# A change to a kernel

A Trainium2 kernel in Tile. Each change is traced through the code before it is run; then its result is given, and at the end why.

## The inputs

From the reference program:

~~~python
D_MODEL = 2048
BATCH = 1
SEQ = 256
DEPTH = 1
D_MIX = D_MODEL
D_LRU = D_MIX // 2
D_RET = D_MIX - D_LRU
LRU_BLOCKS = 8
LRU_BLOCK_W = D_LRU // LRU_BLOCKS
CONV_W = 4
LRU_C = 8.0
RET_HEADS = 8
RET_HD = D_RET // RET_HEADS
CHUNK = 128
ROPE_BASE = 10000.0
D_FF = ((8 * D_MODEL + 3 * 256 - 1) // (3 * 256)) * 256
EPS = 1e-6
SPLITS = (D_LRU, 2 * D_LRU, 2 * D_LRU + D_RET, 2 * D_LRU + 2 * D_RET, 2 * D_LRU + 3 * D_RET)
D_IN = 2 * D_LRU + 4 * D_RET
kernel_name = "hymba_rglru_retention_hybrid"
_drawn_inputs = setup_inputs
def setup_inputs(seed: int = 0) -> dict:
    key = jax.random.key(seed)
    ks = jax.random.split(key, 20)
    f32 = jnp.float32
    def nrm(k, shape, scale):
        return jax.random.normal(k, shape, f32) * scale
    u = jax.random.uniform(ks[8], (DEPTH, D_LRU), f32, 0.9, 0.999)
    s = u ** (1.0 / LRU_C)
    lru_lambda = jnp.log(s) - jnp.log1p(-s)
    return {
        "x": nrm(ks[0], (BATCH, SEQ, D_MODEL), 1.0),
        "ln1_w": 1.0 + nrm(ks[1], (DEPTH, D_MODEL), 0.02),
        "w_in": nrm(ks[2], (DEPTH, D_MODEL, D_IN), D_MODEL ** -0.5),
        "conv_w": nrm(ks[3], (DEPTH, CONV_W, D_LRU), CONV_W ** -0.5),
        "conv_b": nrm(ks[4], (DEPTH, D_LRU), 0.01),
        "gate_a_w": nrm(ks[5], (DEPTH, LRU_BLOCKS, LRU_BLOCK_W, LRU_BLOCK_W), LRU_BLOCK_W ** -0.5),
        "gate_a_b": nrm(ks[6], (DEPTH, D_LRU), 0.01),
        "gate_x_w": nrm(ks[7], (DEPTH, LRU_BLOCKS, LRU_BLOCK_W, LRU_BLOCK_W), LRU_BLOCK_W ** -0.5),
        "gate_x_b": nrm(ks[9], (DEPTH, D_LRU), 0.01),
        "lru_lambda": lru_lambda,
        "ret_gn_w": 1.0 + nrm(ks[10], (DEPTH, D_RET), 0.02),
        "w_out": nrm(ks[11], (DEPTH, D_MIX, D_MODEL), D_MIX ** -0.5),
        "ln2_w": 1.0 + nrm(ks[12], (DEPTH, D_MODEL), 0.02),
        "w_ffn_gate": nrm(ks[13], (DEPTH, D_MODEL, D_FF), D_MODEL ** -0.5),
        "w_ffn_up": nrm(ks[14], (DEPTH, D_MODEL, D_FF), D_MODEL ** -0.5),
        "w_ffn_down": nrm(ks[15], (DEPTH, D_FF, D_MODEL), D_FF ** -0.5),
        "final_norm_w": 1.0 + nrm(ks[16], (D_MODEL,), 0.02),
    }
def setup_inputs(seed=0):
    import zlib
    import numpy as np
    out = dict(_drawn_inputs(seed))
    spreads = {}
    factors = {'ln1_w': 2.929,
     'conv_b': 9.048,
     'gate_a_b': 64.0,
     'gate_x_b': 64.0,
     'ret_gn_w': 6.952,
     'ln2_w': 4.275,
     'final_norm_w': 8.456}
    for name, (base, spread) in spreads.items():
        noise = np.random.default_rng([zlib.crc32(name.encode()), seed]).standard_normal(out[name].shape)
        drawn = base * np.exp(spread * noise) if base else spread * noise
        out[name] = __import__('jax').numpy.asarray(drawn.astype(out[name].dtype))
    for name, factor in factors.items():
        out[name] = (out[name] * factor).astype(out[name].dtype)
    return out
~~~

## The kernel

This version passes the check below. Parts that the changes do not touch are left out, as marked.

~~~python
import math
from contextlib import ExitStack
import concourse.bass as bass
import concourse.tile as tile
from concourse import mybir
from concourse._compat import with_exitstack
F32 = mybir.dt.float32
F32R = mybir.dt.float32r
AF = mybir.ActivationFunctionType
ALU = mybir.AluOpType
PSUM = bass.MemoryType.PSUM
P = 128
D = 2048
S = 256
KT = D // P
DFF = 5632
FT = DFF // P
NLRU = 8
NH = 8
EPS = 1e-6
TINY = 1e-30
C_LN1, C_LN2, C_CW, C_CB, C_BA, C_BX, C_LAM, C_GN = 0, 16, 32, 64, 72, 80, 88, 96
N_SMALL = 104
SUMMED = ((), (4, 5), (1, 2, 3)) + ((0, 1, 2, 3),) * 10
SUMMED_OUT, SUMMED_FFN = (4, 5), (0, 1, 2, 3)
PLAIN = ((4, 5, 6, 7, 0, 1, 2, 3),) * 2 + (tuple(range(8)),) * 11
STEPS = ("pppspppspp", "ppspdpspsdp", "pspsdpsdpsdp") + ("psdhsdhsdhsdhp",) * 9 + ("psdpsdpsddp",)
EARLY_DOWN = (0, 1, 2)
SUMMED_DOWN = (9, 12, 15, 17, 19), (5, 7, 9, 11, 13, 15, 17)
ORDER_DOWN = (3, 4, 0, 5, 6, 1, 7, 8, 2) + tuple(range(9, 22)), tuple(range(22))
@with_exitstack
def tile_hymba_layer(ctx: ExitStack, tc: tile.TileContext, A: dict, out: bass.AP):
    nc = tc.nc
    v, act, pool, pe = nc.vector, nc.scalar, nc.gpsimd, nc.tensor
    cpool = ctx.enter_context(tc.tile_pool(name="consts", bufs=1))
    apool = ctx.enter_context(tc.tile_pool(name="acts", bufs=60))
    edge = ctx.enter_context(tc.tile_pool(name="edge", bufs=1, side="right"))
    edge.tile([P, 24], F32, name="edge_pad")
    kept_stack = ctx.enter_context(ExitStack())
    xpool = kept_stack.enter_context(tc.tile_pool(name="resid", bufs=8, side="right"))
    rpool = ctx.enter_context(tc.tile_pool(name="raw", bufs=6))
    wpool = ctx.enter_context(tc.tile_pool(name="split", bufs=4))
    early = ctx.enter_context(ExitStack())
    epool = early.enter_context(tc.tile_pool(name="conv", bufs=2))
    tpool = early.enter_context(tc.tile_pool(name="tmp", bufs=6))
    late, resid = [], [xpool]
    more_raw, more_split, counts = [], [], [0, 0]
    pmm = ctx.enter_context(tc.tile_pool(name="pmm", bufs=4, space=PSUM))
    paux = ctx.enter_context(tc.tile_pool(name="paux", bufs=4, space=PSUM))
    counter = [0]
    def nm(s):
        counter[0] += 1
        return f"{s}_{counter[0]}"
    def act_tile(name, dt=F32):
        return apool.tile([P, 512], dt, tag="act", name=nm(name))
    def res_tile(name, dt=F32):
        return resid[0].tile([P, 512], dt, tag="xh", name=nm(name))
    def split_tiles():
        counts[0] += 1
        n = counts[0] % (4 + len(more_split))
        p = more_split[n - 4] if n >= 4 else wpool
        return [p.tile([P, 1024], F32R, tag=g, name=nm(g)) for g in ("wh", "wl")]
    def raw_tile():
        counts[1] += 1
        p = more_raw[0] if more_raw and counts[1] % 4 == 0 else rpool
        return p.tile([P, 1024], F32, tag="raw", name=nm("raw"))
    def late_tile(name, dt=F32):
        return late[0].tile([P, 512], dt, tag="late", name=nm(name))
    def tmp(name):
        return tpool.tile([P, S], F32, tag="tmp", name=nm(name))
    def bank(name):
        return pmm.tile([P, 512], F32, tag="mm", name=nm(name))
    def aux(name):
        return paux.tile([P, 512], F32, tag="aux", name=nm(name))
    xt = []
    for i in range(KT // 2):
        xt.append(xpool.tile([P, 512], F32, tag="xh", name=f"x_{i}"))
    small = cpool.tile([P, N_SMALL], F32, name="small")
    def xs(k):
        return xt[k // 2][:, (k % 2) * S : (k % 2) * S + S]
    ident = cpool.tile([P, P], F32, name="ident")
    ones = cpool.tile([P, P], F32, name="ones")
    eps_t = cpool.tile([P, 1], F32, name="eps_t")
    v.memset(ones, 1.0)
    v.memset(eps_t, EPS)
    warm = cpool.tile([P, 1], F32, name="warm")
    act.activation(out=warm, in_=eps_t, func=AF.Tanh)
    ps_warm = aux("warm")
    for _ in range(9):
        pe.matmul(ps_warm[:, :P], ones, ones, start=True, stop=True)
    def col(c):
        return small[:, c : c + 1]
    def split(dst_h, dst_l, src):
        act.copy(out=dst_h, in_=src)
        v.tensor_tensor(out=dst_l, in0=src, in1=dst_h.bitcast(F32), op=ALU.subtract)
    class Unit:
        n_loads = 2
        def __init__(self, src, pieces=1, before=None, after=None):
            self.src, self.pieces, self.before, self.after = src, pieces, before, after
            self.h, self.l = [], []
        def load(self, j):
            raw = raw_tile()
            h, l = split_tiles()
            n = 1024 // self.pieces
            for p in range(self.pieces):
                o = p * n
                nc.sync.dma_start(out=raw[:, o : o + n], in_=self.src[:, j * 1024 + o : j * 1024 + o + n])
                if self.before:
                    self.before(j * self.pieces + p)
            for p in range(self.pieces):
                o = p * n
                split(h[:, o : o + n], l[:, o : o + n], raw[:, o : o + n])
                if self.after:
                    self.after(j * self.pieces + p)
            self.h.append(h)
            self.l.append(l)
        def part(self, k, w, c0, cw):
            o = k * w + c0
            j, o = o // 1024, o % 1024
            return self.h[j][:, o : o + cw], self.l[j][:, o : o + cw]
    halfway = []
    program = []
    def mm_fm1(ps, wh, wl, hl, first, last):
        pe.matmul(ps, wh, hl[:, :S], start=first, stop=False)
        pe.matmul(ps, wh, hl[:, S:], start=False, stop=False)
        pe.matmul(ps, wl, hl[:, :S], start=False, stop=last)
    def mm_tm(ps, hl, t, wh, wl, first, last):
        if isinstance(hl, tuple):
            h, l, o = hl
            ah, al = h[:, o + t * P : o + t * P + P], l[:, o + t * P : o + t * P + P]
        else:
            ah, al = hl[:, t * P : t * P + P], hl[:, S + t * P : S + t * P + P]
        pe.matmul(ps, ah, wh, start=first, stop=False)
        pe.matmul(ps, ah, wl, start=False, stop=False)
        pe.matmul(ps, al, wh, start=False, stop=last)
    def halves(ps, dst):
        act.copy(out=dst, in_=ps[:, S : 2 * S])
        v.tensor_tensor(out=dst, in0=ps[:, :S], in1=dst, op=ALU.add)
    def fm_tile(unit, acts, order, post, room=bank):
        def run():
            ps = room("fm")
            for n in range(0, len(order), 2):
                if n == 8 and halfway:
                    halfway.pop()()
                two = [(*unit.part(k, P, 0, P), acts[k]) for k in order[n : n + 2]]
                for i, (wh, _, hl) in enumerate(two):
                    pe.matmul(ps, wh, hl, start=n + i == 0, stop=False)
                for i, (_, wl, hl) in enumerate(two):
                    pe.matmul(ps[:, :S], wl, hl[:, :S], start=False, stop=n + i == len(order) - 1)
            post(ps)
        program.append(([unit], run))
    def tm_block(units, acts, post, together=1, split=()):
        pieces = [(0, 0, 512)] + [(1, c0, cw) for c0, cw in split or [(0, 512)]]
        ps = {}
        def mm(unit, i, k, piece):
            t, c0, cw = piece
            wh, wl = unit.part(k, 512, c0, cw)
            first, last = i == 0 and k == 0, i == len(units) - 1 and k == 3
            mm_tm(ps[piece][:, c0 : c0 + cw], acts(4 * i + k), t, wh, wl, first, last)
        def chunk(first, group):
            def run():
# ... lines 162 to 177 left out
        for i in range(n):
            program.append(([units[i]], chunk(i, [units[i]])))
        program.append((units[n:], chunk(n, units[n:])))
    later = []
    def defer(steps, f):
        later.append([steps, f])
    def tick():
        due = []
        for e in later:
            e[0] -= 1
        due = [e for e in later if e[0] <= 0]
        for e in due:
            later.remove(e)
        for e in due:
            e[1]()
    def rsqrt_small(dst, var, scale, n):
        t0 = cpool.tile([P, n], F32, name=nm("rs0"))
        t1 = cpool.tile([P, n], F32, name=nm("rs1"))
        act.activation(out=t1, in_=var, func=AF.Sqrt, scale=scale, bias=eps_t)
        v.tensor_scalar(out=t0, in0=var, scalar1=scale, scalar2=EPS, op0=ALU.mult, op1=ALU.add)
        v.reciprocal(out=t1, in_=t1)
        v.tensor_tensor(out=t0, in0=t0, in1=t1, op=ALU.mult)
        v.tensor_tensor(out=t0, in0=t0, in1=t1, op=ALU.mult)
        v.tensor_scalar(out=t0, in0=t0, scalar1=-0.5, scalar2=1.5, op0=ALU.mult, op1=ALU.add)
        v.tensor_tensor(out=dst, in0=t0, in1=t1, op=ALU.mult)
    def rms_scale(sumsq, r_tok, r_bc, then=None):
        ps = aux("rms")
        for t in range(2):
            pe.matmul(ps[:, 2 * t : 2 * t + 2], sumsq[:, t * P : t * P + P], ones[:, 0:2], start=True, stop=True)
        rsqrt_small(r_tok, ps[:, 0:4:2], 1.0 / D, 2)
        dg = tmp("diag")
        for t in range(2):
            v.tensor_scalar(
                out=dg[:, t * P : t * P + P], in0=ident, scalar1=r_tok[:, t : t + 1], scalar2=None, op0=ALU.mult
            )
        def spread():
            ps2 = aux("rmsb")
            pe.matmul(ps2[:, :S], ones, dg, start=True, stop=True)
            act.copy(out=r_bc, in_=ps2[:, :S])
            if then:
                then()
        halfway.append(spread)
    r1_tok = cpool.tile([P, 2], F32, name="r1_tok")
    r1 = cpool.tile([P, S], F32, name="r1")
    r2_tok = cpool.tile([P, 2], F32, name="r2_tok")
    sumsq = cpool.tile([P, 512], F32, name="sumsq")
    u = [None] * KT
    def make_u(k):
        hl = act_tile("u", F32R)
        act.activation(out=hl[:, :S], in_=xs(k), func=AF.Copy, scale=col(C_LN1 + k))
        v.scalar_tensor_tensor(
            out=hl[:, S:], in0=xs(k), scalar=col(C_LN1 + k), in1=hl[:, :S].bitcast(F32),
            op0=ALU.mult, op1=ALU.subtract,
        )
        u[k] = hl
    def squares():
        for i in range(KT // 2):
            sq = act_tile("sq") if i else sumsq
            act.activation(out=sq, in_=xt[i], func=AF.Square)
            if i:
                pool.tensor_tensor(out=sumsq, in0=sumsq, in1=sq, op=ALU.add)
        pool.tensor_tensor(out=sumsq[:, :S], in0=sumsq[:, :S], in1=sumsq[:, S:], op=ALU.add)
    gw = [None] * 4
    c2 = cpool.tile([P, NLRU], F32, name="c2")
    xcs = [None] * NLRU
    xc = [None] * 4
    tt = [None] * 4
    iu = [None] * 4
    hs = [None] * 4
    def pair(lst, n, name):
        if lst[n // 2] is None:
            lst[n // 2] = act_tile(name)
        return lst[n // 2][:, (n % 2) * S : (n % 2) * S + S]
    def load_gates():
        for i in range(4):
            raw = act_tile("gw")
            nc.sync.dma_start(out=raw, in_=A["gates"][i])
            gw[i] = (act_tile("gh", F32R), act_tile("gl", F32R))
            split(gw[i][0], gw[i][1], raw)
    def lru_decay():
        lam = small[:, C_LAM : C_LAM + NLRU]
        n8 = [P, NLRU]
        al, e, q, s, p = (cpool.tile(n8, F32, name=nm("lam")) for _ in range(5))
# ... lines 261 to 278 left out
    def lru_in(n, ps):
        xe = epool.tile([P, 260], F32, tag="xe", name=nm("xe"))
        pool.memset(xe[:, 0:3], 0.0)
        t = tmp("lx")
        halves(ps, t)
# ... lines 284 to 292 left out
    def lru_gate(n):
        c = pair(xc, n, "xc")
        ps = aux("gate")
        for g in range(2):
            wh, wl = (w[:, (n % 2) * 256 + g * P : (n % 2) * 256 + g * P + P] for w in gw[n // 2])
            mm_fm1(ps[:, g * S : g * S + S], wh, wl, xcs[n], True, True)
        r, i = tmp("r"), tmp("i")
        act.activation(out=r, in_=ps[:, :S], func=AF.Sigmoid, bias=col(C_BA + n))
# ... lines 301 to 303 left out
        v.tensor_scalar(out=t, in0=t, scalar1=TINY, scalar2=None, op0=ALU.max)
        pool.tensor_tensor(out=pair(iu, n, "iu"), in0=i, in1=c, op=ALU.mult)
    root = [None] * 4
    def lru_roots():
        for i in range(4):
            root[i] = act_tile("root")
            act.activation(out=root[i], in_=tt[i], func=AF.Sqrt)
    def lru_scan(n):
        t, s = pair(tt, n, "tt"), pair(root, n, "root")
        p, a, b = tmp("p"), tmp("a"), tmp("b")
        v.scalar_tensor_tensor(out=p, in0=t, scalar=1.0, in1=s, op0=ALU.add, op1=ALU.mult)
        v.reciprocal(out=p, in_=p)
        v.scalar_tensor_tensor(out=a, in0=t, scalar=1.0, in1=s, op0=ALU.subtract, op1=ALU.mult)
        v.scalar_tensor_tensor(out=a, in0=a, scalar=-1.0, in1=p, op0=ALU.mult, op1=ALU.mult)
        act.activation(out=b, in_=s, func=AF.Square)
        v.tensor_tensor(out=b, in0=b, in1=t, op=ALU.add)
        v.tensor_tensor(out=b, in0=b, in1=p, op=ALU.mult)
        v.tensor_tensor(out=b, in0=b, in1=pair(iu, n, "iu"), op=ALU.mult)
        v.tensor_tensor_scan(out=pair(hs, n, "hs"), data0=a, data1=b, initial=0.0, op0=ALU.mult, op1=ALU.add)
    y, yf = [None] * (KT // 2), [None] * (KT // 2)
    def y_half(k):
        if k % 2 == 0:
            yf[k // 2] = act_tile("yf")
        return yf[k // 2][:, (k % 2) * S : (k % 2) * S + S]
    def y_done(k):
        if k % 2:
            y[k // 2] = Left(yf[k // 2], k // 2 in SUMMED_OUT)
    def lru_out(n, ps):
        g, q = tmp("g"), tmp("q")
        halves(ps, g)
        v.tensor_tensor(out=g, in0=g, in1=r1, op=ALU.mult)
        act.activation(out=q, in_=g, func=AF.Square, scale=math.sqrt(0.044715))
        v.scalar_tensor_tensor(out=q, in0=q, scalar=1.0, in1=g, op0=ALU.add, op1=ALU.mult)
        act.activation(out=q, in_=q, func=AF.Tanh, scale=math.sqrt(2.0 / math.pi))
        v.scalar_tensor_tensor(out=g, in0=q, scalar=1.0, in1=g, op0=ALU.add, op1=ALU.mult)
        v.scalar_tensor_tensor(
            out=y_half(n), in0=g, scalar=0.5, in1=pair(hs, n, "hs"), op0=ALU.mult, op1=ALU.mult
        )
        y_done(n)
        cb, t = divmod(n, 2)
        htok[cb, t] = res_tile("htok")
        nc.sync.dma_start(out=htok[cb, t], in_=A["x_tok"][t * P : t * P + P, cb * 512 : cb * 512 + 512])
    trig = [None]
    cr = cpool.tile([P, S], F32, name="cr")
    sr = cpool.tile([P, S], F32, name="sr")
    decay = [None] * NH
    qk = {}
    vv = [None] * 4
    sg = [None] * 4
    oo = [None] * 4
    def load_ret():
        for h in range(NH):
            decay[h] = act_tile("decay")
            pool.dma_start(out=decay[h][:, :384], in_=A["decay"][h])
    def rope_tables():
        pool.tensor_tensor(out=cr, in0=trig[0][:, :S], in1=r1, op=ALU.mult)
        pool.tensor_tensor(out=sr, in0=trig[0][:, S:], in1=r1, op=ALU.mult)
    half = {}
    def qk_half(which, j, e, ps):
        t = tmp("qk")
        halves(ps, t)
        half[(which, j, e)] = t
        if e == 1:
            a, b = half.pop((which, j, 0)), t
            o = act_tile("rope")
            m, n = tmp("m"), tmp("n")
            pool.tensor_tensor(out=m, in0=b, in1=sr, op=ALU.mult)
            pool.tensor_tensor(out=n, in0=a, in1=sr, op=ALU.mult)
            v.tensor_tensor(out=a, in0=a, in1=cr, op=ALU.mult)
            v.tensor_tensor(out=b, in0=b, in1=cr, op=ALU.mult)
            for g in range(2):
                rows, cs = slice(64 * g, 64 * g + 64), slice(S * g, S * g + S)
# ... lines 376 to 378 left out
    def v_out(c, t, ps):
        vv[2 * t + c] = act_tile("v")
        act.activation(out=vv[2 * t + c], in_=ps, func=AF.Copy, scale=r1_tok[:, t : t + 1])
    def rg_out(c, t, ps):
        g, s = act_tile("rg"), act_tile("sg")
        act.activation(out=g, in_=ps, func=AF.Copy, scale=r1_tok[:, t : t + 1])
        act.activation(out=s, in_=g, func=AF.Tanh, scale=0.5)
        v.scalar_tensor_tensor(out=s, in0=s, scalar=1.0, in1=g, op0=ALU.add, op1=ALU.mult)
        sg[2 * t + c] = s
    def head(h):
        cs = slice(S * (h % 2), S * (h % 2) + S)
        q, k = qk[("q", h // 2)][:, cs], qk[("k", h // 2)][:, cs]
        ps = aux("sc")
        pe.matmul(ps[:, 0:S], k[:, 0:P], q, start=True, stop=True)
        pe.matmul(ps[:, S : S + P], k[:, P:S], q[:, P:S], start=True, stop=True)
        sc = act_tile("sc")
        v.tensor_tensor(out=sc[:, :384], in0=ps[:, :384], in1=decay[h][:, :384], op=ALU.mult)
        def pv():
            c, o = h // 4, (h % 4) * P
            po = aux("pv")
            v0, v1 = vv[c][:, o : o + P], vv[2 + c][:, o : o + P]
            pe.matmul(po[:, 0:P], sc[:, 0:P], v0, start=True, stop=True)
            pe.matmul(po[:, P : 2 * P], sc[:, P : 2 * P], v0, start=True, stop=False)
            pe.matmul(po[:, P : 2 * P], sc[:, 2 * P : 3 * P], v1, start=False, stop=True)
            for t in range(2):
                if oo[2 * t + c] is None:
                    oo[2 * t + c] = act_tile("o")
                act.copy(out=oo[2 * t + c][:, o : o + P], in_=po[:, t * P : t * P + P])
                st = epool.tile([P, 6], F32, tag="st", name=nm("st"))
# ... lines 408 to 410 left out
    mv = cpool.tile([P, 16, 2], F32, name="mv")
    gr = cpool.tile([P, 16], F32, name="gr")
    gnh = cpool.tile([P, NH], F32, name="gnh")
    gm = cpool.tile([P, 16], F32, name="gm")
# ... lines 415 to 417 left out
        v.scalar_tensor_tensor(out=gm[:, ns], in0=mv[:, ns, 0], scalar=-1.0, in1=gr[:, ns], op0=ALU.mult, op1=ALU.mult)
        for t in range(2):
            o = oo[2 * t + c]
            for h in range(4):
                n = 8 * c + 4 * t + h
                oh = o[:, h * P : h * P + P]
                act.activation(out=oh, in_=oh, func=AF.Identity, scale=gr[:, n : n + 1], bias=gm[:, n : n + 1])
            v.tensor_tensor(out=o, in0=o, in1=sg[2 * t + c], op=ALU.mult)
        if c == 0:
            v.tensor_scalar(out=gnh, in0=small[:, C_GN : C_GN + NH], scalar1=0.5, scalar2=None, op0=ALU.mult)
    def ret_y(h):
        ps = aux("yt")
        for t in range(2):
            o = oo[2 * t + h // 4][:, (h % 4) * P : (h % 4) * P + P]
            pe.transpose(ps[:, t * P : t * P + P], o, ident)
        act.activation(out=y_half(NLRU + h), in_=ps[:, :S], func=AF.Copy, scale=gnh[:, h : h + 1])
        y_done(NLRU + h)
    hh = [None] * (KT // 2)
    htok = {}
    class Left:
        names = ("a11", "a21", "a12", "a22", "s1", "s2", "s3", "s4")
        def __init__(self, f, sums):
            self.h, self.l = [act_tile("ah", F32R)], [act_tile("al", F32R)]
            split(self.h[0], self.l[0], f)
            if sums:
                a11, a21, a12, a22 = (f[:, n * P : n * P + P] for n in range(4))
                g = act_tile("s")
                s1, s2, s3, s4 = (g[:, n * P : n * P + P] for n in range(4))
                v.tensor_tensor(out=s1, in0=a22, in1=a21, op=ALU.subtract)
                v.tensor_tensor(out=s2, in0=a11, in1=s1, op=ALU.add)
                v.tensor_tensor(out=s3, in0=a11, in1=a21, op=ALU.subtract)
                v.tensor_tensor(out=s4, in0=a12, in1=s2, op=ALU.subtract)
                self.h.append(act_tile("sh", F32R))
                self.l.append(act_tile("sl", F32R))
                split(self.h[1], self.l[1], g)
        def __getitem__(self, which):
            n = self.names.index(which)
            o = n % 4 * P
            return self.h[n // 4][:, o : o + P], self.l[n // 4][:, o : o + P]
    sq2 = cpool.tile([P, 2, 4], F32, name="sq2")
    v2 = cpool.tile([P, 2], F32, name="v2")
    turns = []
    kept = nc.dram_tensor("kept_rows", (4, 2, P, 512), F32, kind="Internal").ap()
    def out_post(d):
        def turn(p):
            pt, f = room(d)("ht"), act_tile("hf")
            for c in range(2):
                for t in range(2):
                    h = htok[p // 2, t][:, (p % 2) * S + c * P : (p % 2) * S + c * P + P]
                    pe.transpose(pt[:, c * S + t * P : c * S + t * P + P], h, ident)
            for c in range(2):
                cs = slice(c * S, c * S + S)
                act.activation(out=f[:, cs], in_=pt[:, cs], func=AF.Copy, scale=col(C_LN2 + 2 * p + c))
            hh[p] = Left(f, p in SUMMED_FFN)
        def post(c, ps):
            cb, t = 2 * d + int(c[2]) - 1, int(c[1]) - 1
            h = htok[cb, t]
            v.tensor_tensor(out=h, in0=ps, in1=h, op=ALU.add)
            act.activation(out=act_tile("junk"), in_=h, func=AF.Square, accum_out=sq2[:, t, cb : cb + 1])
            act.dma_start(out=kept[cb, t], in_=h)
            if t:
                turns.extend(lambda p=p: turn(p) for p in (2 * cb, 2 * cb + 1))
            if (cb, t) == (3, 1):
                v.tensor_reduce(out=v2, in_=sq2, axis=mybir.AxisListType.X, op=ALU.add)
                rsqrt_small(r2_tok, v2, 1.0 / D, 2)
        return post
    NB = DFF // 512
    ff = [None] * (FT // 2)
    class Quad:
        n_loads = 2
        def __init__(self, src, sums, before=None):
            self.src, self.sums, self.before = src, sums, before
            self.parts = {}
            self.apart = False
        def cut(self, names, raw):
            if self.apart:
                for n, name in enumerate(names):
                    self.parts[name] = act_tile("bh", F32R), act_tile("bl", F32R)
                    split(*self.parts[name], raw[:, n * 512 : n * 512 + 512])
                return
            h, l = split_tiles()
            split(h, l, raw)
            for n, name in enumerate(names):
                self.parts[name] = h[:, n * 512 : n * 512 + 512], l[:, n * 512 : n * 512 + 512]
        def load(self, half):
            r = raw_tile()
            nc.sync.dma_start(out=r, in_=self.src[:, half * 1024 : half * 1024 + 1024])
            if half == 0 and self.before:
                self.before()
            if not self.sums:
                self.cut(("b22", "b21") if half else ("b11", "b12"), r)
                return
            if half == 0:
                self.ra = r
                self.parts["b11"] = act_tile("bh", F32R), act_tile("bl", F32R)
                split(*self.parts["b11"], r[:, :512])
                return
            self.cut(("b22", "b21"), r)
            self.add(r)
            self.cut(("t1", "t3"), self.ra)
            self.cut(("t2", "t4"), r)
        def add(self, r):
            b11, b12, b22, b21 = self.ra[:, :512], self.ra[:, 512:], r[:, :512], r[:, 512:]
            for dst, a, b in ((b11, b11, b12), (b12, b12, b22), (b22, b11, b22), (b21, b22, b21)):
                v.tensor_tensor(out=dst, in0=a, in1=b, op=ALU.add)
    EIGHT = (
# ... lines 524 to 526 left out
    LAST = tuple(e for c in ("c11", "c21", "c12", "c22") for e in EIGHT if e[0] == c)
    SEVEN = (
# ... lines 529 to 531 left out
    DIRECT = ("c11", "a12", "b21"), ("c21", "a22", "t4"), ("c12", "s4", "b22")
    def room(m):
        return (aux, bank)[m % 2]
    def three(p, left, right, first, last, onto=False):
        (ah, al), (bh, bl) = left, right
        pe.matmul(p, ah, bh, start=first, stop=False, skip_group_check=onto)
        pe.matmul(p, ah, bl, start=False, stop=False, skip_group_check=onto)
        pe.matmul(p, al, bh, start=False, stop=last, skip_group_check=onto)
    def block(index, quads, lefts, post, ps, tail, early={}, ordered=False):
        n = len(quads) - 2
        todo = []
        for i, q in enumerate(quads[:n]):
            todo += [(i, *e, 0, 512) for e in (DIRECT if isinstance(q, Direct) else SEVEN if q.sums else EIGHT)]
        for c, c0, cw, *some in tail:
            four = [(n, c, a, b, c0, cw, i) for i in range(n, len(quads)) for o, a, b in EIGHT if o == c[:3]]
            todo += four[some[0] if some else slice(None)]
        firsts, lasts = {}, {}
        for m, (_, c, *_) in enumerate(todo):
            firsts.setdefault(c, m)
            lasts[c] = m
        closed = {c: max([firsts[c]] + [m for m, e in enumerate(todo) if e[:2] < (n,) and e[1] == c]) for c in early}
        at = [0]
        onto = {e[0] for e in EIGHT} if any(isinstance(q, Direct) for q in quads) else ()
        def step(i):
            def run():
                while at[0] < len(todo) and todo[at[0]][0] == i:
                    m, (_, c, a, b, c0, cw, *q) = at[0], todo[at[0]]
                    first = firsts[c] == m and c not in onto
                    if first:
                        ps[c] = room(index + (c[0] == "p" or len(c) > 3))(c)
                    q = q[0] if q else i
                    right = tuple(t[:, c0 : c0 + cw] for t in quads[q].parts[b])
                    p, shut = ps[c][:, c0 : c0 + cw], closed.get(c, len(todo))
                    three(p, lefts[quads[q].pair][a], right, first, m in (lasts[c], shut), m > shut or c in onto)
                    if shut == m:
                        early[c]()
# ... lines 568 to 571 left out
        for i in range(n):
            program.append(([quads[i]], step(i)))
            if i in hooks[ordered]:
                program.append(([], hooks[ordered][i]))
        def end():
            with tc.manual_schedule(engines={nc.tensor.engine}) if ordered else ExitStack():
                step(n)()
        program.append((quads[n:], end))
    class Shared(Quad):
        hl = None, None
        def load(self, half):
            r = raw_tile()
            nc.sync.dma_start(out=r, in_=self.src[:, half * 1024 : half * 1024 + 1024])
            if half == 0 and self.before:
                self.before()
            h, l = self.hl
            if half == 0:
                self.ra = r
                h, l = self.hl = split_tiles()
                self.parts["b11"] = h[:, :512], l[:, :512]
                split(*self.parts["b11"], r[:, :512])
                return
            self.add(r)
            self.parts["t2"] = h[:, 512:], l[:, 512:]
            split(*self.parts["t2"], r[:, :512])
            self.cut(("t1", "t3"), self.ra)
            self.parts["t4"] = act_tile("t4h", F32R), act_tile("t4l", F32R)
            split(*self.parts["t4"], r[:, 512:])
    class Direct(Quad):
        n_loads = 1
        def __init__(self, shared):
            super().__init__(shared.src, True)
            self.shared = shared
        def load(self, half):
            r = raw_tile()
            nc.sync.dma_start(out=r, in_=self.src[:, 1024:2048])
            self.cut(("b22", "b21"), r)
            self.parts["t4"] = self.shared.parts["t4"]
    class HalfOf:
        n_loads = 1
        def __init__(self, quad, half):
            self.quad, self.half = quad, half
        def load(self, j):
            self.quad.load(self.half)
    class Block:
        def __init__(self, index, src, lefts, post, steps, summed, before=None):
            self.index, self.src, self.lefts, self.post, self.steps = index, src, lefts, post, steps
            self.summed = summed
            self.shared = [Shared(src(i), True, before and (lambda i=i: before(i))) for i in self.summed]
            self.ps = {}
        def share(self, m):
            left, right, last = self.lefts[self.summed[m]], self.shared[m].parts, m == len(self.summed) - 1
            ps = self.ps
            for c, a, b in (("c11", "a11", "b11"), ("c22", "s1", "t1"), ("c21", "s3", "t3"), ("c12", "s2", "t2")):
                if m == 0:
                    ps[c] = room(self.index)(c)
                three(ps[c], left[a], right[b], m == 0, last)
            if not last:
                return
# ... lines 631 to 637 left out
        def direct(self, m, quad):
            for c, a, b in DIRECT:
                three(self.ps[c], self.lefts[self.summed[m]][a], quad.parts[b], False, False, True)
        def plain(self, i, quad, first, last, some=slice(None)):
            ps, onto, seen = self.ps, bool(self.summed), set()
            for n, (c, a, b) in enumerate((LAST if last else EIGHT)[some]):
                if first and n == 4:
                    while turns:
                        turns.pop(0)()
                start = c not in ps
                if start:
                    ps[c] = room(self.index)(c)
                stop = last and c in seen
                three(ps[c], self.lefts[i][a], quad.parts[b], start, stop, onto)
                seen.add(c)
                if stop:
                    self.post(c, ps[c])
        def put(self, after):
            plain = [i for i in PLAIN[self.index] if i not in self.summed]
            for k, kind in enumerate(self.steps):
                if kind == "p":
                    i, n = plain.pop(0), len(plain)
                    quad = Quad(self.src(i), False)
                    run = lambda i=i, quad=quad, k=k, n=n: self.plain(i, quad, k == 0, n == 0)
                elif kind == "h":
                    at = self.steps[:k].count("h") % 2
                    if not at:
                        i = plain.pop(0)
                        whole = Quad(self.src(i), False)
                    quad = HalfOf(whole, at)
                    some = slice(4 * at, 4 * at + 4)
                    run = lambda i=i, quad=whole, some=some: self.plain(i, quad, False, False, some)
                elif kind == "d":
                    m = self.steps[:k].count("d")
                    quad = Direct(self.shared[m])
                    run = lambda m=m, quad=quad: self.direct(m, quad)
                else:
                    m = self.steps[:k].count("s")
                    quad = after.shared[m]
                    run = lambda m=m: after.share(m)
                program.append(([quad], run))
    def ffn_post(j):
        gated = [None, None]
        def turn(b):
            pt = room(j)("ft")
            for c in range(2):
                for t, g in enumerate(gated):
                    o = c * S + t * P
                    pe.transpose(pt[:, o : o + P], g[:, (2 * b + c) * P : (2 * b + c) * P + P], ident)
            ff[2 * j + b] = act_tile("ff")
            act.copy(out=ff[2 * j + b], in_=pt)
        def post(c, ps):
            t = int(c[1]) - 1
            r = r2_tok[:, t : t + 1]
            if c[2] == "1":
                gated[t] = act_tile("gated")
                act.activation(out=gated[t], in_=ps, func=AF.Silu, scale=r)
                return
            v.scalar_tensor_tensor(out=gated[t], in0=ps, scalar=r, in1=gated[t], op0=ALU.mult, op1=ALU.mult)
            if t:
                for b in range(2):
                    if j < NB - 1:
                        turns.append(lambda b=b: turn(b))
                    else:
                        defer(2, lambda b=b: turn(b))
        return post
    fw = [None] * 4
    def load_fw():
        for c in range(4):
            fw[c] = late_tile("fw")
            pool.dma_start(out=fw[c], in_=A["final_norm_w"][c * 512 : c * 512 + 512].partition_broadcast(P))
    ssq = cpool.tile([P, 2, 5], F32, name="ssq")
    pre = cpool.tile([P, 2], F32, name="pre")
    m3 = cpool.tile([P, 2], F32, name="m3")
    r3 = cpool.tile([P, 2], F32, name="r3")
    rw3 = cpool.tile([P, 2], F32, name="rw3")
    dl = [None] * (FT // 2)
    def make_left(p):
        if dl[p] is None:
            dl[p] = Left(ff[p], p in EARLY_DOWN + SUMMED_DOWN[0] + SUMMED_DOWN[1])
    def down_block(d, ahead):
        ps = {} if d else ahead.ps
        def tile_of(c):
            return 2 * d + int(c[2]) - 1, int(c[1]) - 1
        def into(c, a, b=None, op=ALU.add):
            h = htok[tile_of(c)]
            t = a
            if b is not None:
                t = act_tile("part")
                v.tensor_tensor(out=t, in0=a, in1=b, op=ALU.subtract)
            v.tensor_tensor(out=h, in0=h, in1=t, op=op)
            return t
        def post(c):
            if c == "p1":
                ps["a1"] = act_tile("part")
                act.copy(out=ps["a1"], in_=ps[c])
                into("c11", ps["a1"])
            elif c == "p7":
                n = act_tile("n")
                v.tensor_tensor(out=n, in0=ps["p6"], in1=ps["a1"], op=ALU.subtract)
                into("c12", n, ps["p5"])
                m = into("c21", n, ps["p7"], ALU.subtract)
                into("c22", m, ps["p5"])
            elif c[0] == "c":
                cb, t = tile_of(c)
                if d and c[:3] == "c22":
                    c0 = S * (c == "c22b")
                    down_post(cb, t, c0, S, ps[c][:, c0 : c0 + S])
                else:
                    h = htok[cb, t]
                    v.tensor_tensor(out=h, in0=ps[c], in1=h, op=ALU.add)
                    down_post(cb, t, 0, 512)
        n = FT // 2
        quads = []
        for i in ORDER_DOWN[d]:
            if d == 0 and i in EARLY_DOWN:
                quads.append(Direct(ahead.shared[EARLY_DOWN.index(i)]))
            else:
                quads.append(Quad(A["w_down"][d * n + i], i in SUMMED_DOWN[d], lambda i=i: make_left(i)))
            quads[-1].pair = i
        if d:
            quads[-1].apart = quads[-2].apart = True
        tail = [("c11", 0, 512), ("c12", 0, 512), ("c21", 0, 512)]
        def half_over():
            h = htok[3, 1][:, S:]
            act.copy(out=h, in_=ps["c22"][:, S:])
            v.tensor_tensor(out=ps["c22b"][:, S:], in0=ps["c22b"][:, S:], in1=h, op=ALU.add)
        early = {}
        if d:
            early["c22"] = lambda: v.tensor_tensor(out=ps["c22"], in0=ps["c22"], in1=htok[3, 1], op=ALU.add)
            early["c22b"] = half_over
            tail[:0] = [("c22b", S, S, slice(0, 1))]
            tail += [("c22", 0, S), ("c22b", S, S, slice(1, 4))]
        else:
            tail.append(("c22", 0, 512))
        block(NB + 2 + d, quads, dl, post, ps, tail, early=early, ordered=d == 1)
    def down_post(cb, t, c0, cw, src=None):
        h = htok[(cb, t)][:, c0 : c0 + cw]
        src = h if src is None else src
        f = None if cb < 2 else fw[cb][:, c0 : c0 + cw]
        n = cb + (c0 > 0)
        j = act_tile("junk")
        act.activation(out=j[:, :cw], in_=src, func=AF.Square, accum_out=ssq[:, t, n : n + 1])
        p = pre[:, t : t + 1]
        if cb < 3:
            if cb < 2:
                defer(13 + 2 * cb + t, lambda: v.tensor_tensor(out=h, in0=h, in1=fw[cb], op=ALU.mult))
                return
            pool.tensor_tensor(out=h, in0=h, in1=f, op=ALU.mult)
# ... lines 787 to 817 left out
    def load_x(k):
        if k == 0:
            nc.sync.dma_start(out=small, in_=A["small"])
        if k < 2:
            nc.sync.dma_start(out=xt[0][:, k * S : k * S + S], in_=A["x"][0][:, k * S : k * S + S])
        elif k % 2 == 0:
            nc.sync.dma_start(out=xt[k // 2], in_=A["x"][k // 2])
# ... lines 825 to 827 left out
    def v0_out(t, ps, c0, cw):
        vv[2 * t] = act_tile("v")
        act.copy(out=vv[2 * t], in_=ps)
        if t == 0:
            return
        nc.sync.dma_start(out=ident, in_=A["ident"])
        squares()
        defer(2, load_gates)
        defer(3, lambda: halfway.append(lambda: rms_scale(sumsq[:, :S], r1_tok, r1, then)))
    def then():
        for t in range(2):
            pool.tensor_scalar(out=vv[2 * t], in0=vv[2 * t], scalar1=r1_tok[:, t : t + 1], scalar2=None, op0=ALU.mult)
        defer(2, lru_decay)
        trig[0] = act_tile("trig")
        nc.sync.dma_start(out=trig[0], in_=A["trig"])
    tm_block(v0, lambda k: u[k], v0_out)
    for n in range(NLRU):
        def post(ps, n=n):
            defer(max(1, 4 - n), lambda: lru_in(n, ps))
            defer(max(9, 12 - n), lambda: lru_gate(n))
            if n == NLRU - 1:
                defer(10, lru_roots)
                for m in range(NLRU):
                    defer((12, 15, 18, 20, 22, 24, 26, 28)[m], lambda m=m: lru_scan(m))
        fm_tile(Unit(A["w_lx"][n]), u, range(KT), post, room=aux if n in (2, 3, 6, 7) else bank)
    first = [True]
    for which in ("k", "q"):
        for j in range(4):
            for e in range(2):
                def post(ps, which=which, j=j, e=e):
                    if first[0]:
                        rope_tables()
                        first[0] = False
                    if (which, j, e) == ("q", 1, 0):
                        load_ret()
                    qk_half(which, j, e, ps)
# ... lines 864 to 866 left out
        def post(t, ps, c0, cw, c=c):
            rg_out(c, t, ps)
            if t == 1:
                defer(2, lambda: group_norm(c))
                for h in range(4):
                    defer(4 + h // 2, lambda h=h: ret_y(4 * c + h))
        tm_block([Unit(A["w_rg"][4 * c + i]) for i in range(4)], lambda k: u[k], post)
    head_at = len(program) - 8
    for n in range(NLRU):
        fm_tile(Unit(A["w_lg"][n]), u, range(KT), lambda ps, n=n: lru_out(n, ps))
    near, far = ExitStack(), ExitStack()
    def near_begins():
        early.close()
        more_split.append(near.enter_context(tc.tile_pool(name="split_near", bufs=1, reuse_waits="tile")))
    def near_stops():
        more_split.clear()
    def near_ends():
        near.close()
        late.append(ctx.enter_context(tc.tile_pool(name="late", bufs=4, reuse_waits="tile")))
        load_fw()
    def far_begins():
        kept_stack.close()
        more_split.append(
            far.enter_context(tc.tile_pool(name="split_far", bufs=1, side="right", reuse_waits="tile"))
        )
        more_raw.append(
            far.enter_context(tc.tile_pool(name="raw_far", bufs=2, side="right", reuse_waits="tile"))
        )
    def far_stops():
        more_split.pop()
        more_raw.clear()
    def far_ends():
        far.close()
        resid[0] = ctx.enter_context(tc.tile_pool(name="resid_back", bufs=8, side="right", reuse_waits="tile"))
        for key in [(cb, t) for cb in range(4) for t in range(2)]:
            htok[key] = res_tile("htok")
            pool.dma_start(out=htok[key], in_=kept[key])
    hooks = {0: {9: far_stops, 12: far_ends}, 1: {5: near_stops, 8: near_ends}}
    blocks = [Block(d, lambda i, d=d: A["w_out"][8 * d + i], y, out_post(d), STEPS[d], SUMMED[d]) for d in range(2)]
    blocks += [
        Block(2 + j, lambda i, j=j: A["w_gu"][8 * j + i], hh, ffn_post(j), STEPS[2 + j], SUMMED[2 + j])
        for j in range(NB)
    ]
    down = Block(NB + 2, lambda i: A["w_down"][i], dl, None, "", EARLY_DOWN, make_left)
    for b, after in zip(blocks, blocks[1:] + [down]):
        if b.index == 0:
            program.append(([], near_begins))
        if b.index == 3:
            program.append(([], far_begins))
        b.put(after)
    for d in range(2):
        down_block(d, down)
    AHEAD = 3
    loads = [(un, j) for units, _ in program for un in units for j in range(un.n_loads)]
    done, need = 0, 0
    for step, (units, run) in enumerate(program):
        need += sum(un.n_loads for un in units)
        while done < min(len(loads), need + AHEAD):
            un, j = loads[done]
# ... lines 926 to 933 left out
def _fm(w, np):
    k, n = w.shape
    return w.reshape(k // P, P, n // P, P).transpose(2, 1, 0, 3).reshape(n // P, P, k)
def _tm(w, np):
    k, n = w.shape
    a = w.reshape(k // 512, 4, P, n // 512, 512).transpose(3, 0, 2, 1, 4)
    return a.reshape(n // 512 * (k // 512), P, 2048)
def _sides(w):
    k, n = w.shape
    a = w.reshape(k, n // 1024, 2, 512)
    return (a[:, :, e].reshape(k, n // 2) for e in range(2))
def _quads(left, right, np):
    k, n = left.shape
    a, b = (w.reshape(k // 256, 2, P, n // 512, 512).transpose(3, 0, 1, 2, 4) for w in (left, right))
    q = np.stack([a[:, :, 0], b[:, :, 0], b[:, :, 1], a[:, :, 1]], axis=3)
    return q.reshape(n // 512 * (k // 256), P, 2048)
def _rope_order(np):
    idx = []
    for j in range(NH // 2):
        for e in range(2):
            for h in (2 * j, 2 * j + 1):
                idx.extend(range(h * P + 64 * e, h * P + 64 * e + 64))
    return np.array(idx)
def kernel(**inputs):
# ... lines 958 to 965 left out
    def cols(a):
        return a.reshape(-1, P).T
# ... lines 968 to 1002 left out
    for name, a in arrays.items():
        a = np.ascontiguousarray(a)
        feed[f"in_{name}"] = a
        aps[name] = nc.dram_tensor(f"in_{name}", a.shape, mybir.dt.from_np(a.dtype), kind="ExternalInput").ap()
    out = nc.dram_tensor("out", (S, D), F32, kind="ExternalOutput").ap()
# ... lines 1008 to 1012 left out
~~~

## The check

Each version is built for the chip and then run in the instruction-level simulator with its race detector on. The run must end, and the outputs must be finite and agree with the reference within bounds. A version can fail by a data race, a semaphore race, a deadlock, NaN or inf, wrong values, a read of memory that it has not written, or a refusal by the build. The simulator fills memory that was never written with NaN and refuses most reads of bytes that still belong to an earlier tile. Tile gives a tile its slot at its first write; tiles of one tag take their slots in the order in which the code first writes them, while other ready work may be reordered; a deadlock over slots is found when the kernel is built.

## Change 1, to the kernel above

~~~diff
--- before.py
+++ after.py
@@ -21,10 +21,10 @@
 TINY = 1e-30
 C_LN1, C_LN2, C_CW, C_CB, C_BA, C_BX, C_LAM, C_GN = 0, 16, 32, 64, 72, 80, 88, 96
 N_SMALL = 104
-SUMMED = ((), (4, 5), (1, 2, 3)) + ((0, 1, 2, 3),) * 10
+SUMMED = ((), (4, 5), (2, 3)) + ((0, 1, 2, 3),) * 10
 SUMMED_OUT, SUMMED_FFN = (4, 5), (0, 1, 2, 3)
 PLAIN = ((4, 5, 6, 7, 0, 1, 2, 3),) * 2 + (tuple(range(8)),) * 11
-STEPS = ("pppspppspp", "ppspdpspsdp", "pspsdpsdpsdp") + ("psdhsdhsdhsdhp",) * 9 + ("psdpsdpsddp",)
+STEPS = ("pppspppspp", "ppspdpsdpp", "pspdpsdpspsp") + ("psdhsdhsdhsdhp",) * 9 + ("psdpsdpsddp",)
 EARLY_DOWN = (0, 1, 2)
 SUMMED_DOWN = (9, 12, 15, 17, 19), (5, 7, 9, 11, 13, 15, 17)
 ORDER_DOWN = (3, 4, 0, 5, 6, 1, 7, 8, 2) + tuple(range(9, 22)), tuple(range(22))
@@ -44,7 +44,7 @@
     epool = early.enter_context(tc.tile_pool(name="conv", bufs=2))
     tpool = early.enter_context(tc.tile_pool(name="tmp", bufs=6))
     late, resid = [], [xpool]
-    more_raw, more_split, counts = [], [], [0, 0]
+    more_raw, more_split, counts = [], [], [0]
     pmm = ctx.enter_context(tc.tile_pool(name="pmm", bufs=4, space=PSUM))
     paux = ctx.enter_context(tc.tile_pool(name="paux", bufs=4, space=PSUM))
     counter = [0]
@@ -60,9 +60,8 @@
         n = counts[0] % (4 + len(more_split))
         p = more_split[n - 4] if n >= 4 else wpool
         return [p.tile([P, 1024], F32R, tag=g, name=nm(g)) for g in ("wh", "wl")]
-    def raw_tile():
-        counts[1] += 1
-        p = more_raw[0] if more_raw and counts[1] % 4 == 0 else rpool
+    def raw_tile(brief=False):
+        p = more_raw[0] if more_raw and brief else rpool
         return p.tile([P, 1024], F32, tag="raw", name=nm("raw"))
     def late_tile(name, dt=F32):
         return late[0].tile([P, 512], dt, tag="late", name=nm(name))
@@ -603,7 +602,7 @@
             super().__init__(shared.src, True)
             self.shared = shared
         def load(self, half):
-            r = raw_tile()
+            r = raw_tile(True)
             nc.sync.dma_start(out=r, in_=self.src[:, 1024:2048])
             self.cut(("b22", "b21"), r)
             self.parts["t4"] = self.shared.parts["t4"]
~~~

### Trace

1. The hunks, in order.
 - `SUMMED[2]` goes from (1, 2, 3) to (2, 3): block 2 has two `Shared` and two `Direct` quads, and quad 1 becomes plain.
 - `STEPS[1]` becomes "ppspdpsdpp" and `STEPS[2]` becomes "pspdpsdpspsp". These set the order of loads, share steps and PSUM use.
 - `counts` loses its raw counter.
 - `raw_tile(brief=False)` takes `more_raw[0]` only when brief (tag "raw", pool "raw_far", two slots), otherwise `rpool` (six slots).
 - `Direct.load` calls `raw_tile(True)`.

 Indirectly, the number of `split_tiles()` calls changes, and with it the choice `n = counts[0] % (4 + len(more_split))`.

2. Do the step strings agree with the tuples? Block 1 needs 6 plain, 2 direct and 2 shares for block 2. "ppspdpsdpp" has p at 0, 1, 3, 5, 8, 9, d at 4, 7 and s at 2, 6. Block 2 needs 8 − 2 = 6 plain, 2 direct and 4 shares for block 3. "pspdpsdpspsp" has p at 0, 2, 4, 7, 9, 11, d at 3, 6 and s at 1, 5, 8, 10. Both end in p, so `last` (n == 0) is true on the final step. The counts close.

3. Are the left operands ready? Block 1's share steps read `hh[2]` and `hh[3]` as "s1", "s2", "s3". Block 0's turns make `hh[0..3]` inside block 1's first plain step, at `if first and n == 4`. `Left(f, p in SUMMED_FFN)` still builds the sums for 0 to 3. Block 2's plain steps use 0, 1, 4, 5, 6, 7; `hh[4..7]` come from turns run in its first step, and `hh[1]` has a11 to a22 from the first split. Every name exists before its first read.

4. PSUM: block 2 accumulates in `room(2)`, which is aux. Its first share is at step 2 of block 1, after block 0's turns have used aux in step 0. Block 3's first share is at step 1 of block 2, after block 1's turns in bank. Both positions are unchanged. The closing lines of `share` are left out, but `last = m == len(self.summed) - 1` follows the new length. Direct steps start no group (`False, False, True`) and come after both shares. No fault here.

5. Raw buffers: `Direct.load` reads `r` only through `self.cut`, so a raw_far tile is released after two splits. `Shared.load` and a summed `Quad` keep `self.ra` into the next load, but now from `rpool`. In the down block the Directs sit at positions 2, 5 and 8 of `ORDER_DOWN[0]`, before `far_stops` at 9. Two raw_far slots suffice, and the raw change holds no cycle.

6. Does the shifted call count matter to the split pools? Calls per item:
 - a `Unit` makes 2 (one per load);
 - a plain `Quad` makes 2 (one `cut` per half);
 - a `Shared` makes 2 (`self.hl` at half 0, then `cut(("t1", "t3"), self.ra)` at half 1; t4 comes from `act_tile`);
 - a `Direct` makes 1.

 The first phase covers D_IN = 6144 columns: 8 lx, 16 qk, 8 v, 8 rg and 8 lg units, 48 in all, giving 96 calls. The v units are partly in lines left out. However, 2048 × 6144 elements over P × 2048 per unit is also 48, and rows of `vv` for c = 1 need four beyond `v0`. Gates use `act_tile`.

7. Blocks after that, new version. Block 0: 8 × 2 + 2 × 2 = 20. Block 1: 6 × 2 + 2 × 1 + 2 × 2 = 18 (before: 12 + 2 + 6 = 20). Block 2: 6 × 2 + 2 × 1 + 4 × 2 = 22 (before: 10 + 3 + 8 = 21). The sum through block 2 is 96 + 60 = 156, against 157 before.

8. At `far_begins` (an entry with no units, just before block 3), the loop `while done < min(len(loads), need + AHEAD)` has already run three loads of block 3. Its string is "psdh...": the two loads of the first plain quad, then half 0 of `down`-ward block 4's `shared[0]`. Correction to that wording: the object is simply `blocks[4].shared[0]`, loaded through `after.shared[m]`. So 159 calls are made before `far_begins` appends split_far, against 160 in the old version.

9. Pools around the switch, new version. Call 159: 159 % 5 = 4, so `more_split[0]`, split_near, which has `bufs=1`. This is `self.hl` of block 4's `shared[0]`, holding b11 and later t2. After `far_begins` the modulus is 6. Call 160: 160 % 6 = 4, so split_near again. Call 160 is the `cut(("t1", "t3"), self.ra)` of the same `Shared`. In the old version call 159 was near, 160 % 5 = 0 was wpool, and 161 % 6 = 5 was split_far; there the two tiles of that quad had separate slots.

10. Can the single near slot serve both tiles in turn? The t1/t3 tile gets its slot at its first write, once the b11/t2 tile has had its last read. Those reads are in `share(0)`, in the order c11 with b11, c22 with t1, c21 with t3, c12 with t2. Could the scheduler bring c12 with t2 forward, since it does not read t1 or t3? At m == 0 each pass does `ps[c] = room(self.index)(c)`, and index 4 gives four new tiles of tag "aux". Tiles of one tag are first written in code order, so c12's tile cannot be written before c22's and c21's.

11. The cycle: c22's matmul needs t1; t1 needs the near slot; the slot needs the last read of t2, in c12's matmul; c12's bank needs c22's first write to come before it. No free aux bank breaks this, because the order within the tag binds even with banks free. split_far does not help either, as the pool was fixed by the remainder 4. Tags "wh" and "wl" meet the same cycle.

12. Remaining places: split_far is first used at call 161 and closed after step 12, as before. The loads run at most three ahead, so its tiles are dead at `far_ends`. No new operand form appears, and no pool grows.

13. Weighing: steps 2 to 5 give no fault in indices, data or raw buffers. The one fault is the two consecutive split_near tiles (calls 159 and 160) within one `Shared` whose products must open their banks in order. It depends only on the call count, not on timing, so it should be met on every schedule, as a slot deadlock while the kernel is built. The remaining doubt lies in the call count through the lines left out.

Verdict before the run: it deadlocks (chance of passing: 6 in 100).

### Result

The version deadlocked.

~~~text
DeadlockException: Deadlock detected!
Tile wh_925_4534 (needed by I-4536, InstTensorCopy from kernel.py::93) is waiting for a slot of tag 'wh' of pool 'split_near' (bufs=1); all of that tag's slots are held by wh_920_4485.
Tile wh_969_4726 (needed by I-4728, InstTensorCopy from kernel.py::93) is waiting for a slot of tag 'wh' of pool 'split' (bufs=4); all of that tag's slots are held by wh_940_4594, wh_947_4622, wh_961_4689, wh_966_4708.
Tile wh_980_4775 (needed by I-4777, InstTensorCopy from kernel.py::93) is waiting for a slot of tag 'wh' of pool 'split_far' (bufs=1); all of that tag's slots are held by wh_958_4665.
Tile raw_985_4797 (needed by I-4798, InstDMACopy from kernel.py::503) is waiting for a slot of tag 'raw' of pool 'raw' (bufs=6); all of that tag's slots are held by raw_919_4483, raw_954_4657, raw_968_4724, raw_971_4730, raw_974_4748, raw_982_4791.
Tile raw_1032_5012 (needed by I-5013, InstDMACopy from kernel.py::606) is waiting for a slot of tag 'raw' of pool 'raw_far' (bufs=2); all of that tag's slots are held by raw_1010_4915, raw_979_4773.
If the tiles on a line above must be live at the same time, raise bufs= for their tag or give some of them another tag.
  line 1007, in kernel: with tile.TileContext(nc, schedule_with_timeline_sim=True) as tc:
~~~

## Trying a fix

Steps 9 to 11 found it: `wh_920_4485` is call 159's tile and `wh_925_4534` call 160's, both on `split_near` with bufs=1; the other waits likely follow. The count is one short at `far_begins`, so the repair advances it there and sends the second tile to `split_far`.

~~~diff
--- before.py
+++ after.py
@@ -886,4 +886,5 @@
     def far_begins():
         kept_stack.close()
+        counts[0] += 1
         more_split.append(
             far.enter_context(tc.tile_pool(name="split_far", bufs=1, side="right", reuse_waits="tile"))
~~~

The call after 159 becomes 161, and 161 % 6 = 5 selects `split_far`, so t1 and t2 no longer share a slot. Every later remainder, including those at `far_stops` and `near_stops`, then matches the passing kernel, and `split_near` returns only at 166. No pool grows. The remaining risk is the new raw split: six `rpool` slots for all but Direct loads could hide a second wait, though raw tiles are released by earlier code. Chance of passing: 87 in 100.

The patched version passed the check.

The run confirms that shifting the count removes the slot deadlock, and no second fault shows; it was not run on a chip. The patch cures the fault for the check and takes back no line of the change. It does not prove the rule safe for other counts: `far_stops` lowers the modulus from 6 to 5, so 28 % 6 and 29 % 5 would both pick `split_near`.

## Why change 1 failed

The deciding rule is `n = counts[0] % (4 + len(more_split))`: when `far_begins` raises the modulus, two calls in a row can pick the same one-slot pool. The passing kernel made 157 calls through block 2, so the pair was 160 % 5 = 0 (`wpool`) and 161 % 6 = 5 (`split_far`). Only that count protected these lines; the new step strings and tuple took one call away.

On a chip. The build stops while the instructions are being ordered, so no program exists and nothing reaches a chip.

The trace in hindsight. The trace's forecast was right; steps 7 to 11 decided it.

Step 5 is false in "released after two splits": `Direct.load` makes one `cut`, which runs one `split`, two instructions. This did not touch the finding.

Step 6 rested partly on left-out lines for the v units. The failing pair fits its 96 calls, and so does the patched version, in which moving the count by one is enough. Steps 10 and 11 rest on the first-write order of a tag; the message does not show the aux part.

To carry over. When a change alters the order or number of loads and a running counter modulo a varying pool count picks the buffer, recount the calls up to each change of modulus. Check there that the tiles of one tag that must be live together do not outnumber the slots of the pool on which they fall.
